# A change to a kernel

A Trainium2 kernel in Tile. Each change is traced through the code before it is run; then its result is given, and at the end why.

## The inputs

From the reference program:

~~~python
D_MODEL = 2048
BATCH = 1
SEQ = 512
DEPTH = 1
CHUNK = 64
Q_BLOCK = 128
EPS = 1e-6
CONV_WIDTH = 1024
CONV_K = 3
MLA_HEADS = 16
Q_LORA = 512
KV_LORA = 512
QK_NOPE = 128
QK_ROPE = 64
V_HEAD = 128
MLA_WIDTH = MLA_HEADS * V_HEAD
ROPE_THETA = 10000.0
MEM_TOKENS = 256
MEM_HEADS = 4
MEM_HEAD_DIM = 256
MEM_WIDTH = MEM_HEADS * MEM_HEAD_DIM
IN_SPLITS = (
    CONV_WIDTH, CONV_WIDTH, CONV_WIDTH, CONV_WIDTH,
    Q_LORA, KV_LORA, QK_ROPE, MLA_WIDTH,
    MEM_WIDTH, MEM_WIDTH,
    D_MODEL, D_MODEL, D_MODEL,
)
IN_WIDTH = sum(IN_SPLITS)
kernel_name = "hybrid_conv_mla_memory_block"
_drawn_inputs = setup_inputs
def setup_inputs(seed: int = 0) -> dict:
    key = jax.random.key(seed)
    ks = jax.random.split(key, 24)
    f32 = jnp.float32
    def w(k, shape, fan_in):
        return jax.random.normal(k, shape, f32) * (fan_in ** -0.5)
    def gain(k, shape):
        return 1.0 + 0.02 * jax.random.normal(k, shape, f32)
    x = jax.random.normal(ks[0], (BATCH, SEQ, D_MODEL), f32)
    offsets = jax.random.randint(ks[1], (BATCH, 1), 0, 64, dtype=jnp.int32) * CHUNK
    positions = (offsets + jnp.arange(SEQ, dtype=jnp.int32)[None, :]).astype(jnp.int32)
    mem = jax.random.normal(ks[2], (BATCH, MEM_TOKENS, D_MODEL), f32)
    L = DEPTH
    return {
        "x": x,
        "positions": positions,
        "mem": mem,
        "norm_g": gain(ks[3], (L, D_MODEL)),
        "w_in": w(ks[4], (L, D_MODEL, IN_WIDTH), D_MODEL),
        "conv_w": w(ks[5], (L, CONV_K, CONV_WIDTH), CONV_K),
        "w_conv_out": w(ks[6], (L, CONV_WIDTH, D_MODEL), CONV_WIDTH),
        "mla_q_norm_g": gain(ks[7], (L, Q_LORA)),
        "w_uq": w(ks[8], (L, Q_LORA, MLA_HEADS * (QK_NOPE + QK_ROPE)), Q_LORA),
        "mla_kv_norm_g": gain(ks[9], (L, KV_LORA)),
        "w_ukv": w(ks[10], (L, KV_LORA, MLA_HEADS * (QK_NOPE + V_HEAD)), KV_LORA),
        "mla_qn_nope_g": gain(ks[11], (L, QK_NOPE)),
        "mla_qn_rope_g": gain(ks[12], (L, QK_ROPE)),
        "mla_kn_nope_g": gain(ks[13], (L, QK_NOPE)),
        "mla_kn_rope_g": gain(ks[14], (L, QK_ROPE)),
        "w_mla_out": w(ks[15], (L, MLA_WIDTH, D_MODEL), MLA_WIDTH),
        "mem_norm_g": gain(ks[16], (L, D_MODEL)),
        "w_mem_kv": w(ks[17], (L, D_MODEL, 2 * MEM_WIDTH), D_MODEL),
        "mem_qn_g": gain(ks[18], (L, MEM_HEAD_DIM)),
        "mem_kn_g": gain(ks[19], (L, MEM_HEAD_DIM)),
        "w_mem_out": w(ks[20], (L, MEM_WIDTH, D_MODEL), MEM_WIDTH),
        "w_o": w(ks[21], (L, D_MODEL, D_MODEL), D_MODEL),
    }
def setup_inputs(seed=0):
    import zlib
    import numpy as np
    out = dict(_drawn_inputs(seed))
    spreads = {}
    factors = {'norm_g': 4.709,
     'mla_q_norm_g': 42.467,
     'mla_kv_norm_g': 50.678,
     'mla_qn_nope_g': 48.624,
     'mla_qn_rope_g': 64.0,
     'mla_kn_nope_g': 49.142,
     'mla_kn_rope_g': 64.0,
     'mem_norm_g': 43.198,
     'mem_qn_g': 44.11,
     'mem_kn_g': 46.175}
    for name, (base, spread) in spreads.items():
        noise = np.random.default_rng([zlib.crc32(name.encode()), seed]).standard_normal(out[name].shape)
        drawn = base * np.exp(spread * noise) if base else spread * noise
        out[name] = __import__('jax').numpy.asarray(drawn.astype(out[name].dtype))
    for name, factor in factors.items():
        out[name] = (out[name] * factor).astype(out[name].dtype)
    return out
~~~

## The kernel

This version passes the check below. Parts that the changes do not touch are left out, as marked.

~~~python
from collections import defaultdict
from contextlib import ExitStack
import numpy as np
import concourse.bacc as bacc
import concourse.bass as bass
import concourse.tile as tile
from concourse import mybir
from concourse.bass_utils import run_bass_kernel_spmd
F32 = mybir.dt.float32
F32R = mybir.dt.float32r
I32 = mybir.dt.int32
AF = mybir.ActivationFunctionType
ALU = mybir.AluOpType
AX = mybir.AxisListType
P = 128
S = 512
D = 2048
KB = D // P
NTB = S // P
HS = S // 2
# ... lines 21 to 28 left out
KC = 2
# ... lines 30 to 39 left out
def parts_of(value, bits, n):
    out = []
    for _ in range(n):
# ... lines 43 to 53 left out
class Lines:
    def __init__(self, pool, small, name):
        self.pool, self.small, self.name = pool, small, name
    def tile(self, shape, dtype, name, tag=None, **kw):
        n = 4 * int(np.prod(shape[1:]))
        if n < LINE:
            return self.small.tile(shape, dtype, name=name, tag=tag or f"{self.name}_{name}",
# ... lines 61 to 66 left out
def body(ctx, tc, a, out):
    nc = tc.nc
    act, vec, pool = nc.scalar, nc.vector, nc.gpsimd
    small = ctx.enter_context(tc.tile_pool(name="small", bufs=1))
    def open_pool(name, side="left", bufs=1):
        es = ExitStack()
        p = es.enter_context(tc.tile_pool(name=name, bufs=bufs, side=side, reuse_waits="tile"))
        return Lines(p, small, name), es.close
    const = Lines(ctx.enter_context(tc.tile_pool(name="const", bufs=1)), small, "const")
    wpool = Lines(ctx.enter_context(tc.tile_pool(name="wts", bufs=2)), small, "wts")
    small.tile([P, SMALL_FILL], F32, name="fill")
# ... lines 78 to 91 stand in the diff
            vec.tensor_tensor(out=lo, in0=src, in1=r32(hi), op=ALU.subtract)
        else:
            vec.scalar_tensor_tensor(out=lo, in0=src, scalar=g, in1=r32(hi),
                                     op0=ALU.mult, op1=ALU.subtract)
    def load_w(src, n, cut=False):
        raw = wpool.tile([P, KC, 512], F32, tag="raw", name="raw", bufs=4)
        raw = raw.rearrange("p k n -> p (k n)")[:, :KC * n]
        step = n if cut else KC * n
        for c in range(0, KC * n, step):
            nc.sync.dma_start(raw[:, c:c + step], src[:, c:c + step])
        return raw
    def weights(raw, n, cut=False):
        hi = wpool.tile([P, KC, 512], F32R, tag="whi", name="whi")
# ... lines 105 to 117 left out
    def dense(src, n, xT, mode, tag, nblk=4):
        banks = [bank(tag) for _ in range(nblk)]
        for _ in dense_steps(banks, src, n, xT, mode):
            pass
        return banks
    def dense_steps(banks, src, n, xT, mode, before=None, nk=None, fine=False, cut=False, ahead=()):
        raws = {}
        nblk, nch = len(banks), (nk or len(xT)) // KC
        for c in range(nch):
            if c in ahead:
                raws.update({i: load_w(src[i], n) for i in ahead if i not in raws})
            if before is not None:
                before(c)
            raw = raws[c] if c in raws else load_w(src[c], n, cut and c == 0)
# ... lines 132 to 135 left out
            for done, (i, k) in enumerate(order, 1):
                x = xT[c * KC + k]
                st, sp = c == 0 and k == 0, c == nch - 1 and k == KC - 1
# ... lines 139 to 150 left out
        vec.tensor_scalar(out=t, in0=ss, scalar1=scale, scalar2=eps, op0=ALU.mult, op1=ALU.add)
        pool.tensor_tensor(out=r, in0=t, in1=mhalf[:, :n], op=ALU.pow)
        return r
    def transpose4(src, tag="aux"):
# ... lines 155 to 204 left out
        vec.tensor_scalar(out=v, in0=b[:, :2], scalar1=1.0 / D, scalar2=EPS, op0=ALU.mult, op1=ALU.add)
        pool.tensor_tensor(out=mr, in0=v, in1=mhalf[:, :2], op=ALU.pow)
        vec.tensor_scalar(out=me, in0=v, scalar1=EPS, scalar2=None, op0=ALU.mult)
# ... lines 208 to 218 left out
    def make_hT():
# ... lines 220 to 225 left out
        rows = pst.tile([P, NTB, P], F32, name="xrows")
# ... lines 227 to 230 left out
        for k in range(KB):
            t = pht.tile([P, 2, S], F32R, tag="hT", name="hT", bufs=KB + 1)
            xs = pst.tile([P, S], F32, tag="xs", name="xs", bufs=2)
# ... lines 234 to 241 left out
    for grp in range(4):
        banks = [bank("acc") for _ in range(2)]
        for c, _ in enumerate(dense_steps(banks, a["w_mem_kv"][grp], 512, mT, "T", nk=KB, cut=grp == 0,
                                          before=memory_chunk if grp == 0 else None)):
# ... lines 246 to 286 left out
    for _ in making:
# ... lines 288 to 308 left out
        vec.tensor_scalar(out=ang[:, i, :], in0=invf, scalar1=pos_f[:, i:i + 1], scalar2=None, op0=ALU.mult)
# ... lines 310 to 317 left out
        vec.tensor_scalar(out=o, in0=i, scalar1=inv, scalar2=MAGIC, op0=ALU.mult, op1=ALU.add)
        vec.tensor_scalar(out=o, in0=o, scalar1=-MAGIC, scalar2=None, op0=ALU.add)
    def less(o, i, n, c):
        vec.scalar_tensor_tensor(out=o, in0=n, scalar=-c, in1=i, op0=ALU.mult, op1=ALU.add)
# ... lines 322 to 334 left out
    vec.tensor_scalar(out=ang, in0=ang, scalar1=3.1415925, scalar2=-3.1415925, op0=ALU.min, op1=ALU.max)
# ... lines 336 to 339 left out
    vec.tensor_tensor(out=cs, in0=cs, in1=cs, op=ALU.mult)
    vec.tensor_scalar(out=cs, in0=cs, scalar1=-2.0, scalar2=1.0, op0=ALU.mult, op1=ALU.add)
    for n, (nm, p) in enumerate((("q", pc), ("k", pcr))):
# ... lines 343 to 359 left out
        res = [block()[1] for _ in range(4)]
# ... lines 361 to 365 left out
    def latent(banks, src, n, mode="T"):
        for _ in dense_steps(banks, src, n, hT, mode):
# ... lines 368 to 376 left out
    banks = [bank("acc") for _ in range(NTB)]
    for _ in latent(banks, a["w_ckv0"], 288):
# ... lines 379 to 391 left out
    banks = [bank("aux") for _ in range(NTB)]
    for _ in latent(banks, a["w_ckv1"], 288):
# ... lines 394 to 400 left out
        vec.tensor_tensor(out=s2[:, 0:1], in0=css[i][:, 0:1], in1=css[i][:, 1:2], op=ALU.add)
        vec.tensor_scalar(out=s2[:, 0:1], in0=s2[:, 0:1], scalar1=1.0 / 8.0, scalar2=None, op0=ALU.mult)
# ... lines 403 to 405 left out
        vec.tensor_scalar(out=e, in0=s2[:, 0:1], scalar1=1.0 / 64, scalar2=EPS, op0=ALU.mult, op1=ALU.add)
        vec.tensor_scalar(out=e, in0=e, scalar1=EPS, scalar2=None, op0=ALU.mult)
        kscale.append((r[:, 0:1], e))
        vec.tensor_scalar(out=krn[:, i, :], in0=b[:, 224:288], scalar1=r[:, 1:2], scalar2=None, op0=ALU.mult)
    def rotate(eng, src, ta, tb, ct, st):
        lo_, hi_ = slice(0, HALF), slice(HALF, 64)
        eng.tensor_tensor(out=ta, in0=src, in1=ct, op=ALU.mult)
        eng.tensor_tensor(out=tb[..., lo_], in0=src[..., hi_], in1=st[..., lo_], op=ALU.mult)
        eng.tensor_tensor(out=tb[..., hi_], in0=src[..., lo_], in1=st[..., hi_], op=ALU.mult)
# ... lines 415 to 428 left out
    def query_latent():
        acc = None
        for f, b in enumerate(banks_q):
# ... lines 432 to 434 left out
            if acc is None:
                acc = sq
# ... lines 437 to 441 left out
        vec.tensor_scalar(out=qe, in0=b[:, :NTB], scalar1=1.0 / 512, scalar2=EPS, op0=ALU.mult, op1=ALU.add)
        vec.tensor_scalar(out=qe, in0=qe, scalar1=EPS, scalar2=None, op0=ALU.mult)
# ... lines 444 to 447 left out
    def project(grp, res, vbank):
# ... lines 449 to 451 left out
        banks = [bank(vbank) for _ in range(NTB)]
# ... lines 453 to 474 left out
        banks = [bank("acc") for _ in range(NTB)]
# ... lines 476 to 492 left out
        vec.tensor_tensor(out=qd, in0=qa, in1=qb, op=ALU.add)
    res0 = []
    first = project(0, res0, "aux")
# ... lines 496 to 513 left out
    def attend(head, h, qrb, kn, vs, qn, qd):
# ... lines 515 to 531 left out
        ps = []
# ... lines 533 to 594 left out
    for grp in range(NG):
# ... lines 596 to 617 left out
    for _ in pj:
        pass
    class Chunk:
        def __init__(self, us, prep, mm, lead=2, pre=None):
# ... lines 622 to 625 left out
    plan, at, phases = [], defaultdict(list), defaultdict(list)
    todo, spare, force, patient = [], [], set(), set()
    now, seq = [-3], [0]
    def later(delay, us, fn):
        seq[0] += 1
        todo.append((now[0] + delay, seq[0], us, fn))
    room_of = {"y": 4, "r0": 1, "r1": 1, "m": 8}
    used = defaultdict(int)
    def when(c, tag, fn):
        def hook():
            if used[tag] >= room_of[tag]:
                when(now[0] + 1, tag, fn)
            else:
                used[tag] += 1
                fn()
        at[c].append(hook)
# ... lines 642 to 654 left out
            return k, wpool.tile([P, KC, 512], dtype, tag="raw", name=name, bufs=4)
        return k, psw.tile([P, KC, 512], dtype, tag="raw", name=name, bufs=6)
# ... lines 657 to 666 left out
    def drive():
        n, npre, nprep, room = len(plan), 0, 0, 0.0
        for c in range(-3, n + 6):
# ... lines 670 to 674 left out
            while npre < n and npre - plan[npre].first <= c:
                if plan[npre].pre is not None:
                    plan[npre].pre()
                    room -= 1.22
                npre += 1
            while nprep < n and nprep - plan[nprep].lead <= c:
                plan[nprep].prep()
# ... lines 682 to 685 left out
            while True:
                t = next((t for t in sorted(todo) if t[0] <= c and getattr(t[3], "by", n + 9) <= c), None)
                if t is None:
                    t = min(todo, default=None)
                    if t is None or t[0] > c or not getattr(t[3], "ready", lambda: True)():
# ... lines 691 to 700 left out
            if 0 <= c < n:
                plan[c].mm()
                for delay, cost, fn in plan[c].done:
                    later(1 + delay, cost, fn)
# ... lines 705 to 708 left out
    def piece(fn, *tiles, by=None):
        def run_():
            fn()
        run_.ready = lambda: all(t() is not None for t in tiles)
        if by is not None:
            run_.by = by
        return run_
    psw = pres = ppq = None
    npart = [0]
    def parts_tile():
        p = wpool
        if psw is not None:
            p = wpool if npart[0] % 3 < 2 else psw
            npart[0] += 1
# ... lines 723 to 738 stand in the diff
            hold = {}
            def load(hold=hold, c=c):
                t = take_raw("W")[1].rearrange("p k n -> p (k n)")
                nc.sync.dma_start(t, src[c])
                hold["raw"] = t
            def prep(hold=hold):
                hi, lo = parts_tile()
                split(hold["raw"], hi, lo)
                raws_free.append("W")
# ... lines 748 to 754 stand in the diff
                        cols = slice(i * P, (i + 1) * P)
                        x, w = xs(c * kc + k), (hi[:, k], lo[:, k])
                        s, m = (w, x) if mode == "F" else (x, w)
                        mm3(banks[i], (s[0][:, cols], s[1][:, cols]), m,
                            c == 0 and k == 0, c == nch - 1 and k == kc - 1)
            k = Chunk(5.44, prep, mm, lead)
            when_raw(max(-3, k.index - early), 1, "W", load)
        return first, banks
    PRODUCTS = (("P1", "X", "00"), ("P7", "Y", "T3"), ("P5", "Z", "T1"), ("P6", "W", "T2"),
# ... lines 764 to 768 left out
    def block_group(src, tokens, consume, loads=(-8, -7, -3, -2), add=None, halves=False):
        first = len(plan)
        w, kinds, bk, sc = {}, {}, {}, {}
        loaded = [0, 2, 4, 1, 3, 5, 6, 7] if halves else list(range(8))
        def load():
            for _ in range(2):
# ... lines 775 to 777 left out
                nc.sync.dma_start(w[i], src[i])
        def done_raw(*idx):
            raws_free.extend(kinds[i] for i in idx)
        for d in loads:
            when_raw(max(-3, first + d), 2, None, load)
        def results(name):
            def u():
                sc["u"] = pres.tile([P, S], F32, tag="u", name="u")
                act.activation(sc["u"], bk["X"], AF.Copy)
            def v():
                sc["v"] = pres.tile([P, S], F32, tag="v", name="v")
                act.activation(sc["v"], bk["Y"], AF.Copy)
            def c11():
                used["r1"] += 1
                sc["r1"] = pres.tile([P, 2, S], F32, tag="r1", name="r1")
                vec.tensor_tensor(out=sc["r1"][:, :, HS:], in0=pair(sc["u"]), in1=pair(sc["v"]), op=ALU.add)
            def c00():
                used["r0"] += 1
                sc["r0"] = pres.tile([P, 2, S], F32, tag="r0", name="r0")
                if add is None:
                    act.activation(sc["r0"][:, :, :HS], pair(bk["X"]), AF.Copy)
                else:
                    for nb in range(2):
                        vec.tensor_tensor(out=sc["r0"][:, nb, :HS], in0=bk["X"][:, nb * HS:(nb + 1) * HS],
                                          in1=add[nb][:, :HS], op=ALU.add)
            def c10():
                vec.tensor_tensor(out=sc["r1"][:, :, :HS], in0=pair(bk["Y"]), in1=pair(sc["u"]), op=ALU.add)
            def c01():
                vec.tensor_tensor(out=sc["r0"][:, :, HS:], in0=pair(bk["Z"]), in1=pair(sc["u"]), op=ALU.add)
            def add_u():
                for nb in range(2):
                    cols = slice(nb * HS, (nb + 1) * HS)
                    vec.tensor_tensor(out=sc["u"][:, cols], in0=sc["u"][:, cols], in1=add[nb][:, HS:], op=ALU.add)
# ... lines 811 to 817 left out
            more = [(0, 0.84, add_u), (0, 1.38, add_1)] if add is not None else []
            return {
                "P1": [(0, 0, u)], "P7": [(0, 0, v)],
                "P5": [(0, 0.69, lambda: vec.tensor_tensor(out=sc["v"], in0=bk["Z"], in1=sc["v"], op=ALU.add))],
                "P6": [(0, 0.69, lambda: vec.tensor_tensor(out=sc["u"], in0=bk["W"], in1=sc["u"], op=ALU.add)),
                       (0, 0.69, c11)],
                "P2": [(0, 0 if add is None else 0.84, c00)],
                "P4": [(0, 0.69, c10)] + more + last(consume(1, lambda: sc["r1"]), "r1"),
                "P3": [(0, 0.69, c01)] + last(consume(0, lambda: sc["r0"]), "r0")}[name]
        for n, ch in HALVES_ORDER if halves else PLAIN_ORDER:
                name, bn, xn = PRODUCTS[n]
                hold = {}
                def pre(name=name, ch=ch, hold=hold):
# ... lines 831 to 834 left out
                    else:
                        hold["s"] = o = w01 if name == "P5" else w00
                        i0, i1, op = {"P5": lambda: (w01, w[4 + ch], ALU.add), "P6": lambda: (w01, w00, ALU.subtract),
                                      "P3": lambda: (w[6 + ch], w00, ALU.subtract)}[name]()
                        vec.tensor_tensor(out=o, in0=i0, in1=i1, op=op)
                        done_raw(*{"P3": (6 + ch,)}.get(name, ()))
                def prep(name=name, ch=ch, hold=hold):
                    src_ = hold["s"] if "s" in hold else w[{"P1": 0, "P4": 4, "P2": 6}[name] + ch]
                    hi, lo = parts_tile()
                    split(src_, hi, lo)
                    done_raw(*{"P5": (2 + ch,), "P4": (4 + ch,), "P3": (ch,)}.get(name, ()))
                    hold["w"] = tuple(t.rearrange("p (k n) -> p k n", k=4) for t in (hi, lo))
# ... lines 847 to 855 stand in the diff
                        cols = slice(nb * P, (nb + 1) * P)
                        for kp in range(4):
                            mm3(o, (hi[:, kp, cols], lo[:, kp, cols]), tokens[4 * ch + kp][xn],
                                opens and nb == 0 and kp == 0, ch == 1 and kp == 3, True)
                k = Chunk(2.88, prep, mm, 2, pre if name in ("P7", "P5", "P6", "P3") else None)
# ... lines 861 to 867 stand in the diff
            kinds[i], t = take_raw()
            w[i] = t.rearrange("p k n -> p (k n)")
            nc.sync.dma_start(w[i], src[i])
        order = list(opening)
        order += [(name, ch) for ch in range(len(opening) // 4, 4) for name in ("P1", "P7", "P5", "P6")]
        order += [("P4", ch) for ch in range(4)]
        order += [(name, ch) for ch in range(4) for name in ("P2", "P3")]
        for i, (name, ch) in enumerate(order):
            b = ("P1", "P7", "P5", "P2").index(name) if name in ("P1", "P7", "P5", "P2") else None
            if b is not None:
                d = max(i - (0, 1, 1, 0)[b] - early, -3 if early < 6 else -9)
                when_raw(max(-3, first + d), 1, None, lambda i=4 * b + ch: load(i))
        def after(name):
            def u():
                used["r0"] += 1
                sc["u"] = pres.tile([P, 2, S], F32, tag="r0", name="u2")
                for tb in range(2):
                    act.activation(sc["u"][:, tb], bk["X"][tb], AF.Copy)
            def v():
                used["r1"] += 1
                sc["v"] = pres.tile([P, 2, S], F32, tag="r1", name="v2")
                for tb in range(2):
                    act.activation(sc["v"][:, tb], bk["Y"][tb], AF.Copy)
            def add(o, i0, i1):
                return [(0, 0.69, piece(lambda tb=tb: vec.tensor_tensor(out=o(tb), in0=i0(tb), in1=i1(tb), op=ALU.add),
                                        by=len(plan) + 9 if i0 is su else end + 1)) for tb in range(2)]
            end = first + max(i for i, (n, _) in enumerate(order) if n == name)
            su, sv = (lambda tb: sc["u"][:, tb]), (lambda tb: sc["v"][:, tb])
            ps = lambda n: lambda tb: bk[n][tb]
            return {"P1": lambda: [(0, 0, piece(u, by=end + 1))], "P7": lambda: [(0, 0, piece(v, by=end + 1))],
                    "P5": lambda: add(sv, ps("Z"), sv),
                    "P6": lambda: add(su, ps("W"), su) + add(sv, su, sv) + results("11", sv, None, None),
                    "P4": lambda: results("10", None, ps("Y"), su),
                    "P2": lambda: results("00", None, ps("X"), None),
                    "P3": lambda: results("01", su, ps("Z"), su)}[name]()
        for name, ch in order:
            bn, xn = {n: (b, x) for n, b, x in PRODUCTS}[name]
            hold = {}
            def pre(name=name, ch=ch, hold=hold):
# ... lines 907 to 910 left out
                else:
                    hold["s"] = o = w01 if name == "P5" else w00
                    i0, i1, op = {"P5": lambda: (w01, w[8 + ch], ALU.add), "P6": lambda: (w01, w00, ALU.subtract),
                                  "P3": lambda: (w[12 + ch], w00, ALU.subtract)}[name]()
                    vec.tensor_tensor(out=o, in0=i0, in1=i1, op=op)
            def prep(name=name, ch=ch, hold=hold):
                src_ = hold["s"] if "s" in hold else w[{"P1": 0, "P4": 8, "P2": 12}[name] + ch]
                hi, lo = parts_tile()
                split(src_, hi, lo)
                raws_free.extend(kinds[i] for i in {"P5": (4 + ch,), "P4": (8 + ch,), "P3": (ch, 12 + ch)}.get(name, ()))
                hold["w"] = tuple(t.rearrange("p (k n) -> p k n", k=KC) for t in (hi, lo))
# ... lines 922 to 931 stand in the diff
                    for k in range(KC):
                        x = tokens[KC * ch + k][xn]
                        mm3(bk[bn][tb], (x[0][:, cols], x[1][:, cols]), tuple(t[:, k] for t in hold["w"]),
# ... lines 935 to 939 left out
    def operands(b0, b1, f):
        d = {"00": (b0[:, 0, :HS], b0[:, 1, :HS]), "T1": (b0[:, 0, HS:], b0[:, 1, HS:]),
             "T3": (f[:, 0, 0], f[:, 1, 0]), "T2": (f[:, 0, 1], f[:, 1, 1]), "T4": (f[:, 0, 2], f[:, 1, 2])}
        if b1 is not None:
            d.update({"10": (b1[:, 0, :HS], b1[:, 1, :HS]), "11": (b1[:, 0, HS:], b1[:, 1, HS:])})
        return d
    pf = None
    def f_tile(p):
        return pf.tile([P, 2, 3, HS], F32R, name=f"f{p}")
    def sums_of(e, o, t1, then=lambda: None):
        t = pres.tile([P, S], F32, tag="u", name="t32")
        t4 = pres.tile([P, HS], F32, tag="v", name="t4", bufs=1)
        vec.tensor_tensor(out=t[:, :HS], in0=o[:, HS:], in1=e[:, HS:], op=ALU.subtract)
        vec.tensor_tensor(out=t1, in0=e[:, HS:], in1=e[:, :HS], op=ALU.subtract)
        vec.tensor_tensor(out=t[:, HS:], in0=t[:, :HS], in1=e[:, :HS], op=ALU.add)
        then()
        vec.tensor_tensor(out=t4, in0=o[:, :HS], in1=t[:, HS:], op=ALU.subtract)
# ... lines 957 to 960 left out
    def build(p, tokens, eo, tag):
        hd = {}
        def sums():
            e, o = hd["eo"] = eo()
            t = hd["t"] = pres.tile([P, S], F32, tag="u", name="t32")
            vec.tensor_tensor(out=t[:, :HS], in0=o[:, HS:], in1=e[:, HS:], op=ALU.subtract)
            vec.tensor_tensor(out=e[:, HS:], in0=e[:, HS:], in1=e[:, :HS], op=ALU.subtract)
            vec.tensor_tensor(out=t[:, HS:], in0=t[:, :HS], in1=e[:, :HS], op=ALU.add)
        def evens():
            hd["f"] = f_tile(p)
            hd["b0"] = block()[0]
            tokens[p] = operands(hd["b0"], None, hd["f"])
            split(hd["eo"][0], hd["b0"][:, 0], hd["b0"][:, 1])
        def forms():
            t4 = pres.tile([P, HS], F32, tag="v", name="t4", bufs=1)
            vec.tensor_tensor(out=t4, in0=hd["eo"][1][:, :HS], in1=hd["t"][:, HS:], op=ALU.subtract)
            split_sums(hd["t"], t4, hd["f"])
        def odds():
            b1 = pht.tile([P, 2, S], F32R, name=f"hU{p + 8}")
            tokens[p] = operands(hd["b0"], b1, hd["f"])
            split(hd["eo"][1], b1[:, 0], b1[:, 1])
            freed(tag)
        return [(1.26, sums), (0.69, evens), (1.53, forms), (0.69, odds)]
    adram = dram.tile([32, P, S], F32, name="adram")
# ... lines 985 to 993 stand in the diff
    def query_parts(grp, banks):
        def one(i):
            h, f = divmod(i, 2)
# ... lines 997 to 999 left out
            split(banks[i], hi, lo, g(G_MQ + f))
            hd["q"].append((hi, lo))
            sq = ppq.tile([P, S], F32, tag=f"sq{f}", name=f"sq{f}", bufs=2)
            act.activation(sq, banks[i], AF.Square)
# ... lines 1004 to 1008 left out
    def query_scales(grp):
        b = bank("aux")
# ... lines 1011 to 1016 left out
        vec.tensor_scalar(out=rs, in0=r, scalar1=MEM_SCALE, scalar2=None, op0=ALU.mult)
        for h in range(2):
            heads[2 * grp + h]["rs"] = rs[:, 4 * h:4 * h + 4]
    def head_scores(head):
# ... lines 1021 to 1023 left out
        for i2 in range(2):
            sb = bank("aux")
# ... lines 1026 to 1031 left out
        def softmax(i2):
# ... lines 1033 to 1035 left out
            nm = ppq.tile([P, 2], F32, tag="nm", name="nm", bufs=2)
            vec.scalar_tensor_tensor(out=nm, in0=mx, scalar=-1.0, in1=rs, op0=ALU.mult, op1=ALU.mult)
# ... lines 1038 to 1049 left out
    def head_turn(head):
# ... lines 1051 to 1053 left out
        def parts_(j):
            hi = ppq.tile([P, S], F32R, tag=f"ph{j}", name=f"ph{j}")
            lo = ppq.tile([P, S], F32R, tag=f"pl{j}", name=f"pl{j}")
            split(bs[j], hi, lo)
            hd["pt"].append((hi, lo))
# ... lines 1059 to 1061 left out
        hd, (grp, h) = heads[head], divmod(head, 2)
# ... lines 1063 to 1083 left out
        for piece in pieces:
            later(*piece)
    at[0].append(lambda: take(query_parts(0, banks_m)))
    _, banks_q = plain_group(a["w_memq"][1], 8, KC, 512, lambda k: hT[k], lead=1, tag="acc")
    plan[7].done = query_parts(1, banks_q)
    attention(0, 0)
    def take_memz(first, banks, grp):
        ys = []
# ... lines 1092 to 1095 left out
        def gate(i):
# ... lines 1097 to 1103 left out
    first, banks_z0 = plain_group(a["w_memz"][0], 8, KC, 512, lambda k: hT[k], lead=1, tag="acc")
# ... lines 1105 to 1116 left out
    first, banks_z1 = plain_group(a["w_memz"][1], 8, KC, 512, lambda k: hT[k])
    plan[first].lead = 1
    take_memz(first, banks_z1, 1)
    tx = [None] * 8
    t1s = {}
    def x_forms(p):
# ... lines 1123 to 1148 left out
        def parts_():
            split_sums(*hold["t"], hold["f"])
# ... lines 1151 to 1194 left out
    def mlaz_group(grp, first):
        ys = {}
        def load(i):
            ys[i] = y_tile(ydram[4 * grp + i])
        for i in (2, 3, 0, 1):
            when(first + 6, "y", lambda i=i: load(i))
        def gate(r, nb, i):
            vec.tensor_tensor(out=r[:, nb], in0=r[:, nb], in1=ys[i], op=ALU.mult)
            freed("y")
        def consume(half, r):
            out_ = []
            for nb in range(2):
                i = 2 * half + nb
                out_ += [(1, 0, lambda nb=nb: act.activation(r()[:, nb], r()[:, nb], AF.Silu)),
                         (1, 0.69, lambda nb=nb, i=i: gate(r(), nb, i)),
                         (3, 0, lambda nb=nb, i=i: nc.scalar.dma_start(adram[16 + 4 * grp + i], r()[:, nb]))]
            return out_
        return consume
    def gate_group(j0):
        def consume(half, r):
            out_ = []
            for nb in range(2):
                out_ += [(1, 0, lambda nb=nb: act.activation(r()[:, nb], r()[:, nb], AF.Sigmoid)),
                         (2, 0, lambda nb=nb: nc.scalar.dma_start(gdram[j0 + 2 * half + nb], r()[:, nb]))]
            return out_
        return consume
    def rows(j, name, tb):
        return 4 * (2 * j + int(name[0])) + 2 * int(name[1]) + tb
    def gate_rows(n0, grp):
        first = len(plan)
        def results(name, o, i0, i1):
            ts = {}
            def made(tb):
                if o is not None:
                    vec.tensor_tensor(out=o(tb), in0=i0(tb), in1=i1(tb), op=ALU.add) if i0 is not None else None
                    ts[tb] = o(tb)
                    return
                used["y"] += 1
                ts[tb] = pres.tile([P, S], F32, tag="y", name="gy", bufs=4)
                if i1 is None:
                    act.activation(ts[tb], i0(tb), AF.Sigmoid)
                else:
                    vec.tensor_tensor(out=ts[tb], in0=i0(tb), in1=i1(tb), op=ALU.add)
            def sigmoid(tb):
                act.activation(ts[tb], ts[tb], AF.Sigmoid)
            def store(tb):
                nc.scalar.dma_start(gdram[n0 + rows(grp, name, tb)], ts[tb])
                if o is None:
# ... lines 1243 to 1249 stand in the diff
        return results
    AFTER_PLAIN = (-3, -2, -1, 0)
    for cb in range(8):
        if cb == 0:
            block_group(a["w_conv"][cb], tx, conv_group(cb), AFTER_PLAIN, halves=True)
        else:
            block_group(a["w_conv"][cb], tx, conv_group(cb))
    for grp in range(4):
        block_group(a["w_mlaz"][grp], tx, mlaz_group(grp, len(plan)))
    for grp in range(4):
# ... lines 1260 to 1266 stand in the diff
        def load(c):
            t = take_raw("W", "araw")[1]
            for k in range(KC):
                nc.sync.dma_start(t[:, k], adram[n0 + KC * c + k])
            raws[c] = t
        def parts_(n):
            if n < 2:
                t = psw.tile([P, KC, 512], F32R, tag="s3", name="act", bufs=2)
            else:
                t = take_raw("p", "act", F32R)[1]
            split(raws[n // KC][:, n % KC], t[:, 0], t[:, 1])
            if n % KC == KC - 1:
                raws_free.append("W")
            acts.append((t[:, 0], t[:, 1]))
        for c in range(4):
# ... lines 1282 to 1294 stand in the diff
            at[g0 + nch].append(lambda: acts_done(j, nch))
        def acts_done(j, nch):
            if j + 4 >= 16 and nch == 4 or j == 14:
                raws_free.extend("p" * 6)
        for grp in range(4):
            if grp < 3 or halves is None:
# ... lines 1301 to 1307 stand in the diff
            nc.scalar.dma_start(mdram[j], sg())
            freed("y")
        return [(0, 0.69, piece(lambda: vec.tensor_tensor(out=sg(), in0=b(), in1=sg(), op=ALU.mult), sg)),
                (1, 0, store)]
    first = projection(a["w_mem_out"], 0, 0, mem_result, mode="T")
    ta = [None] * 8
    for p in range(8):
        def load(p=p):
            eo = pres.tile([P, 2, S], F32, tag=f"r{p % 2}", name="eo")
            for i in range(2):
                nc.sync.dma_start(eo[:, i], adram[16 + p + 8 * i])
            spare.extend(build(p, ta, lambda: (eo[:, 0], eo[:, 1]), f"r{p % 2}"))
        when(first + 3 + 3 * p // 2, f"r{p % 2}", load)
    at[len(plan)].append(flush_spare)
    def mla_rows(grp):
# ... lines 1323 to 1335 stand in the diff
                def sums(tb=tb):
                    t = o(tb) if inx else i0(tb)
                    vec.tensor_tensor(out=t, in0=i0(tb), in1=i1(tb), op=ALU.add)
                def gate(tb=tb):
                    t = ys[name, tb, 0]
                    vec.tensor_tensor(out=o(tb) if inx else t, in0=o(tb) if inx else i0(tb), in1=t, op=ALU.mult)
                    if inx:
                        freed("y")
                def merge(tb=tb):
                    t = o(tb) if inx else ys[name, tb, 0]
                    vec.tensor_tensor(out=t, in0=t, in1=ys[name, tb, 1], op=ALU.add)
# ... lines 1347 to 1364 stand in the diff
    TIMES, FORMS = (5, 5, 8, 8, 12, 12, 14, 16), (7, 7, 10, 10, 14, 14, 16, 20)
    def conv_result(j, b, sg):
        p = j // 2
        m = lambda: ms[p][:, j % 2] if p in ms else None
        def add():
            nc.gpsimd.dma_start(out=m(), in_=sg(), accum_op=ALU.add)
            freed("y")
        need = conv_first + 16 + 4 * (p // 2)
        out_ = [(TIMES[p], 0.69, piece(lambda: vec.tensor_tensor(out=sg(), in0=b(), in1=sg(), op=ALU.mult), sg,
                                       by=conv_first + TIMES[p] + 1)),
                (TIMES[p], 0, piece(add, m, by=conv_first + TIMES[p] + 1))]
        if j % 2:
            for n, (cost, fn) in enumerate(build(p, to, lambda: (ms[p][:, 0], ms[p][:, 1]), "r1" if p == 7 else "m")):
                out_ += [(FORMS[p], cost, piece(fn, by=need + n // 3))]
        return out_
    ASKED, TURNED = (0, 3, 7, 11), (3, 7, 10, 13)
    def turn_sums(n):
        hold, bs = [], []
        def ask():
            for i in range(2):
                t = r32(f_tile(2 * n + i))
                for q in range(2):
                    v = t[:, q].rearrange("p a t -> p (a t)")[:, :S]
# ... lines 1388 to 1396 stand in the diff
                later(0, 0, piece(lambda f=f: copy(f), by=first + TURNED[n]))
        def copy(f):
            p = 2 * n + f // 2
            if f % 2 == 0:
# ... lines 1401 to 1408 left out
        phases[first + TURNED[n]].append(turn)
    conv_first = first = len(plan)
    projection(a["w_conv_out"], 8, 16, conv_result, a["w_conv_last"], GATES)
    for n in range(4):
        turn_sums(n)
    def out_group(grp, early):
        first = len(plan)
# ... lines 1416 to 1422 stand in the diff
        def results(name, o, i0, i1):
            n, t = int(name[0]), int(name[1])
            y = lambda tb: xs.get((name, tb))
            inx = o is not None
            def add(a0, a1, tb):
                vec.tensor_tensor(out=o(tb) if inx else y(tb), in0=a0(tb), in1=a1(tb), op=ALU.add)
            def store(tb, eng):
                eng.dma_start(out[2 * t + tb][:, 1024 * grp + 512 * n:1024 * grp + 512 * (n + 1)],
                              o(tb) if inx else y(tb))
                if not inx:
                    freed("y")
            out_ = []
            for tb in range(2):
                x = lambda tb=tb: y(tb)
                if name == "11":
# ... lines 1438 to 1440 left out
                    out_ += [(0, 0.69, piece(fn, x))]
                elif name == "01":
                    out_ += [(0, 0.69, piece(lambda tb=tb: add(i0, i1, tb), by=first + 28))]
                else:
                    out_ += [(0, 0.69, piece(lambda tb=tb: add(i0, y, tb), x,
                                             by=first + (27 if name == "00" else 20)))]
                    if i1 is not None:
                        out_ += [(0, 0.69, lambda tb=tb: add(y, i1, tb))]
            if name == "10":
                def ahead(tb):
                    ux = lambda: xs["01", tb]
                    vec.tensor_tensor(out=i1(tb), in0=i1(tb), in1=ux(), op=ALU.add)
                    freed("y")
                out_ += [(4, 0.69, piece(lambda tb=tb: ahead(tb), lambda tb=tb: xs.get(("01", tb)))) for tb in range(2)]
            end = grp == 1 and name in ("00", "01")
            for tb in range(2):
                out_ += [(0 if end else 2, 0, lambda tb=tb: store(tb, nc.sync if end and tb else nc.scalar))]
            if inx:
# ... lines 1459 to 1465 stand in the diff
    out_group(1, 6)
    with tc.manual_schedule(engines={mybir.EngineType.Activation, mybir.EngineType.DVE, mybir.EngineType.PE,
                                     mybir.EngineType.Pool}):
# ... lines 1469 to 1482 left out
def two_by_two(w, cols, near=False):
# ... lines 1484 to 1486 left out
    w = w.reshape(2, 2, 4, P, 2, HS)
    w = np.stack([w[k, :, :, :, n] for k, n in ((0, 0), (0, 1), (1, 1), (1, 0))])
    return np.ascontiguousarray(w.transpose(0, 1, 3, 2, 4)).reshape(8, P, 4 * HS)
# ... lines 1490 to 1548 left out
~~~

## The check

Each version is built for the chip and then run in the instruction-level simulator with its race detector on. The run must end, and the outputs must be finite and agree with the reference within bounds. A version can fail by a data race, a semaphore race, a deadlock, NaN or inf, wrong values, a read of memory that it has not written, or a refusal by the build. The simulator fills memory that was never written with NaN and refuses most reads of bytes that still belong to an earlier tile. Tile gives a tile its slot at its first write; tiles of one tag take their slots in the order in which the code first writes them, while other ready work may be reordered; a deadlock over slots is found when the kernel is built.

## Change 1, to the kernel above

~~~diff
--- before.py
+++ after.py
@@ -78,14 +78,10 @@
     top = ctx.enter_context(tc.tile_pool(name="top", bufs=1, side="right"))
     top.tile([P, TOP_FILL], F32, name="topfill")
     dram = ctx.enter_context(tc.tile_pool(name="dram", bufs=1, space=bass.MemoryType.DRAM))
-    psum = ctx.enter_context(tc.tile_pool(name="ps", bufs=2, space=bass.MemoryType.PSUM))
+    psum = ctx.enter_context(tc.tile_pool(name="ps", bufs=4, space=bass.MemoryType.PSUM))
     ctx.enter_context(tc.manual_schedule(engines={mybir.EngineType.SP}))
-    turns = defaultdict(int)
-    def bank_of(tag):
+    def bank(tag):
         return psum.tile([P, 512], F32, tag=tag, name=tag)
-    def bank(tag):
-        turns[tag] += 1
-        return bank_of(f"{tag}{turns[tag] % 2}")
     def split(src, hi, lo, g=None):
         act.activation(hi, src, AF.Copy, scale=1.0 if g is None else g)
         if g is None:
@@ -723,16 +719,11 @@
         hi, lo = (p.tile([P, KC, 512], F32R, tag=t, name=t, bufs=2 if p is wpool else 1).rearrange(
             "p k n -> p (k n)") for t in ("whi", "wlo"))
         return hi, lo
-    pairs = ["aux0", "aux1", "acc0", "acc1"]
-    def take_pairs(n):
-        t = pairs[:n]
-        pairs[:] = pairs[n:] + t
-        return t
-    def next_banks(n=4, tag=None):
-        if tag is not None:
-            return [bank(tag) for _ in range(n)]
-        return [bank_of(t) for t in take_pairs(n // 2) for _ in range(2)]
-    def plain_group(src, nch, kc, n, xs, early=4, lead=2, tag=None, mode="F"):
+    tags = [0]
+    def next_tag():
+        tags[0] += 1
+        return ("aux", "acc")[tags[0] % 2], ("acc", "aux")[tags[0] % 2]
+    def plain_group(src, nch, kc, n, xs, early=4, lead=2, tag=None, mode="F", turn=True):
         banks = []
         first = len(plan)
         for c in range(nch):
@@ -748,7 +739,8 @@
                 hold["w"] = tuple(t.rearrange("p (k n) -> p k n", k=kc) for t in (hi, lo))
             def mm(hold=hold, c=c):
                 if c == 0:
-                    banks.extend(next_banks(n // P if mode == "F" else NTB, tag))
+                    t = tag or (next_tag()[0] if turn else ("aux", "acc")[tags[0] % 2])
+                    banks.extend(bank(t) for _ in range(n // P if mode == "F" else NTB))
                 hi, lo = hold["w"]
                 for i in range(len(banks)):
                     for k in range(kc):
@@ -847,9 +839,9 @@
                 def mm(ch=ch, bn=bn, xn=xn, hold=hold):
                     opens = bn not in bk
                     if not bk:
-                        bk["pairs"] = take_pairs(2)
+                        bk["tag"] = next_tag()[0]
                     if opens:
-                        bk[bn] = bank_of(bk["pairs"]["XYZW".index(bn) // 2])
+                        bk[bn] = bank(bk["tag"])
                     hi, lo = hold["w"]
                     for nb in range(2):
                         o = bk[bn][:, nb * HS:(nb + 1) * HS]
@@ -861,7 +853,7 @@
                 if ch:
                     k.done = results(name)
         return first
-    def block_group_t(src, tokens, results, early=6, opening=()):
+    def block_group_t(src, tokens, results, early=6, opening=(), again=False):
         first = len(plan)
         w, kinds, bk, sc = {}, {}, {}, {}
         def load(i):
@@ -922,10 +914,12 @@
             def mm(name=name, ch=ch, bn=bn, xn=xn, hold=hold):
                 opens = bn not in bk
                 if not bk:
-                    bk["pairs"] = take_pairs(4)
-                    pairs[:] = [bk["pairs"][i] for i in (3, 1, 0, 2)]
+                    t, o = next_tag()
+                    bk["tags"] = dict(zip("XWYZ", (t, t, o, o)))
+                    if not again:
+                        tags[0] += 1
                 if opens:
-                    bk[bn] = [bank_of(bk["pairs"]["XYZW".index(bn)]) for _ in range(2)]
+                    bk[bn] = [bank(bk["tags"][bn]) for _ in range(2)]
                 last = name in ("P2", "P3", "P4", "P6")
                 for tb in range(2):
                     cols = slice(tb * P, (tb + 1) * P)
@@ -985,9 +979,9 @@
     gdram = dram.tile([48, P, S], F32, name="gdram")
     mdram = dram.tile([KB, P, S], F32, name="mdram")
     mydram = dram.tile([8, P, S], F32, name="mydram")
-    def y_tile(src):
+    def y_tile(src, eng=nc.sync):
         t = pres.tile([P, S], F32, tag="y", name="y", bufs=4)
-        nc.sync.dma_start(t, src)
+        eng.dma_start(t, src)
         return t
     ppq, close_q = open_pool("memq", "left")
     heads = {}
@@ -1243,7 +1237,7 @@
                     freed("y")
                 elif tb:
                     freed({"11": "r1", "01": "r0"}[name])
-            out_ = [(0, 0 if i1 is None else 0.69, piece(lambda tb=tb: made(tb), by=first + 29)) for tb in range(2)]
+            out_ = [(0, 0 if i1 is None else 0.69, piece(lambda tb=tb: made(tb), by=first + (27 if name == "00" else 28))) for tb in range(2)]
             if not (o is None and i1 is None):
                 out_ += [(1, 0, lambda tb=tb: sigmoid(tb)) for tb in range(2)]
             return out_ + [(2, 0, lambda tb=tb: store(tb)) for tb in range(2)]
@@ -1260,7 +1254,7 @@
         block_group(a["w_gconv"][grp], tx, gate_group(16 + 4 * grp))
     for n, nm in ((0, "w_gmem"), (2, "w_gmla")):
         for grp in range(2):
-            block_group_t(a[nm][grp], tx, gate_rows(16 * n, grp))
+            block_group_t(a[nm][grp], tx, gate_rows(16 * n, grp), again=n == 0 or grp == 0)
     def projection(weights_, n0, gate, result, halves=None, gates=None, mode="F"):
         first = len(plan)
         acts, raws = [], {}
@@ -1282,13 +1276,14 @@
             when_raw(first + (-4, -2, 0, 1)[c], 1, "W", lambda c=c: load(c))
             for k in range(KC):
                 at[first + (-2, -1, 1, 2)[c]].append(
-                    lambda n=KC * c + k: later(0, 0.69, piece(lambda: parts_(n), lambda: raws.get(n // KC))))
-        def group(src, nch, kc, n, j):
-            g0, banks = plain_group(src, nch, kc, n, lambda k: acts[k], early=3, mode=mode)
+                    lambda n=KC * c + k: later(0, 0.69, piece(lambda: parts_(n), lambda: raws.get(n // KC),
+                                                              by=first + n // KC - 1)))
+        def group(src, nch, kc, n, j, turn=True):
+            g0, banks = plain_group(src, nch, kc, n, lambda k: acts[k], early=3, mode=mode, turn=turn)
             sgs = []
             for i in range(n // P):
                 c = g0 + nch - 2 if gates is None else first + gates[(j + i) // 2]
-                when(c, "y", lambda i=i: sgs.append(y_tile(gdram[gate + j + i])))
+                when(c, "y", lambda i=i: sgs.append(y_tile(gdram[gate + j + i], pool)))
             plan[-1].done = [(d if gates is None else d - (g0 + nch - first), us, fn) for i in range(n // P)
                              for d, us, fn in result(j + i, lambda i=i: banks[i],
                                                      lambda i=i: sgs[i] if i < len(sgs) else None)]
@@ -1301,7 +1296,7 @@
                 group(weights_[grp], 4, KC, 512, 4 * grp)
             else:
                 for i in range(2):
-                    group(halves[i], 2, 4, HS, 12 + 2 * i)
+                    group(halves[i], 2, 4, HS, 12 + 2 * i, i == 0)
         return first
     def mem_result(j, b, sg):
         def store():
@@ -1323,13 +1318,13 @@
         first = len(plan)
         ys = {}
         def load(name, tb, k):
-            ys[name, tb, k] = y_tile((mdram if k else gdram[32:])[rows(grp, name, tb)])
+            ys[name, tb, k] = y_tile((mdram if k else gdram[32:])[rows(grp, name, tb)], pool)
         in_turn("y", [(first + c, lambda name=name, tb=tb, k=k: load(name, tb, k))
                       for c, name in ((12, "11"), (16, "10"), (20, "00"), (24, "01"))
                       for k in range(2) for tb in range(2)])
         def results(name, o, i0, i1):
             y = lambda tb, k: (lambda: ys.get((name, tb, k)))
-            end = first + {"11": 20, "10": 28, "00": 29, "01": 30}[name]
+            end = first + {"11": 20, "10": 28, "00": 27, "01": 28}[name]
             inx = o is not None
             out_ = []
             for tb in range(2):
@@ -1347,18 +1342,19 @@
                     freed("y")
                 if i1 is not None:
                     out_.append((0, 0.69, piece(sums, by=end)))
-                out_ += [(0, 0.69, piece(gate, y(tb, 0), **({} if inx else dict(by=end)))),
-                         (0, 0.69, piece(merge, y(tb, 1)))]
+                d = 3 if name == "01" else 0
+                out_ += [(d, 0.69, piece(gate, y(tb, 0), **({} if inx else dict(by=end)))),
+                         (d, 0.69, piece(merge, y(tb, 1)))]
             def store(tb):
                 nc.scalar.dma_start(mdram[rows(grp, name, tb)], o(tb) if inx else ys[name, tb, 0])
                 if not inx:
                     freed("y")
                 elif tb:
                     freed({"11": "r1", "01": "r0"}[name])
-            return out_ + [(3, 0, lambda tb=tb: store(tb)) for tb in range(2)]
+            return out_ + [(6 if name == "01" else 3, 0, lambda tb=tb: store(tb)) for tb in range(2)]
         return results
     for grp in range(2):
-        block_group_t(a["w_mla_out"][grp], ta, mla_rows(grp), 6 if grp else 5)
+        block_group_t(a["w_mla_out"][grp], ta, mla_rows(grp), 6 if grp else 5, again=grp == 0)
     to = [None] * 8
     ms = {}
     GATES = (4, 4, 7, 7, 10, 12, 13, 14)
@@ -1388,9 +1384,9 @@
                     nc.sync.dma_start(v, mdram[4 * n + 2 * i + q])
                     hold.append(v)
         def turn():
-            spot = 1 if n == 3 else 0
+            t = ("aux", "acc")[(tags[0] + 1) % 2]
             for f in range(4):
-                b = bank_of(pairs[spot + f // 2])
+                b = bank(t)
                 for i in range(NTB):
                     nc.tensor.transpose(out=b[:, i * P:(i + 1) * P], in_=hold[i][:, f * P:(f + 1) * P], identity=ident)
                 bs.append(b)
@@ -1416,7 +1412,7 @@
         xs = {}
         def load(name, tb):
             n, t = int(name[0]), int(name[1])
-            xs[name, tb] = y_tile(a["xrow"][2 * t + tb][:, 1024 * grp + 512 * n:1024 * grp + 512 * (n + 1)])
+            xs[name, tb] = y_tile(a["xrow"][2 * t + tb][:, 1024 * grp + 512 * n:1024 * grp + 512 * (n + 1)], pool)
         for c, name in ((9, "11"), (13, "10"), (18, "00"), (20, "01")):
             for tb in range(2):
                 when(first + c, "y", lambda name=name, tb=tb: load(name, tb))
@@ -1459,7 +1455,7 @@
                 out_ += [(0 if end else 2, 0, lambda: freed({"11": "r1", "01": "r0"}[name]))]
             return out_
         opening = [(name, ch) for names in (("P1",), ("P7",), ("P5", "P6")) for ch in range(3) for name in names]
-        block_group_t(a["w_o"][grp], to, results, early, () if grp else opening)
+        block_group_t(a["w_o"][grp], to, results, early, () if grp else opening, again=grp == 0)
     start = len(plan)
     patient.update(range(start - 4, start + 12))
     out_group(0, 5)
~~~

### Trace

1. The hunks, in order.
 - `psum` goes from `bufs=2` to `bufs=4`. `bank_of` and `turns` go, so tags aux0/aux1/acc0/acc1 become aux/acc.
 - `pairs`, `take_pairs` and `next_banks` are replaced by `tags` and `next_tag`. `plain_group` gains `turn`.
 - `plain_group.mm` and `block_group.mm` take one tag for four banks.
 - `block_group_t` gains `again` and maps X,W to one tag and Y,Z to the other.
 - `y_tile` gains `eng`. Loads in `group`, `mla_rows` and `out_group` move to `pool`.
 - `by` changes in `gate_rows`, `mla_rows` and `parts_`. Delays change for "01" in `mla_rows`.
 - `turn` takes the tag opposite the current one. Callers pass `again` and `turn`.

2. PSUM space. Before: four tags of 2 banks, 8 banks. After: aux 4 and acc 4, 8 banks. Each tile is `[P, 512]` F32, 2048 bytes, one bank. The Trainium skill's PSUM page gives 8 banks of 2 KiB per partition, so the pool fits exactly.

3. Names. `bank` is defined before its users. Outside the old `bank` itself, `bank_of` was called in `next_banks`, `block_group`, `block_group_t` and `turn`, and all four are rewritten. `pairs` was used in the same places. In `block_group_t`, `opens = bn not in bk` is evaluated before `bk["tags"]` is stored, and "tags" is no bank name. `zip("XWYZ", (t, t, o, o))` covers every bank. In `y_tile`, `eng=nc.sync` is bound at definition, and `pool` is `nc.gpsimd` from `act, vec, pool = ...`.

4. First trips of `next_tag`. `tags[0]` starts at 0. Query group 1 and memz 0 pass `tag="acc"` and do not count. memz 1 has no tag, so the count becomes 1 and the tag is acc. Question: does acc then hold memz 0 beyond capacity? memz 1 wants four banks right after memz 0's eight chunks, so memz 0's banks must be read by then. The gate lines of `take_memz` are left out. Query group 1 to memz 0 was the same succession on acc before, while attention keeps using aux. Nothing printed gives a later reader.

5. Block groups. The first takes count 2 (aux), then acc, aux, and so on. There are 8 + 4 + 4 = 16 groups, counts 2 to 17, the last on acc. X, Y, Z and W are four banks of one tag, and the same tag returns two groups later. The readers (`u`, `v`, the adds of P5 and P6, `c00`, `c10`, `c01`) are queued one chunk after their product, so a whole group lies between. Closes.

6. First transposed group: count 18, t = aux, o = acc. With no `opening`, chunk 0 opens X (2 aux), 1 Y (2 acc), 2 Z (2 acc), 3 W (2 aux). acc belonged to the last block group, whose final results are queued for chunk 0. `drive` works the queue before `plan[c].mm()`, so they can be emitted ahead of Y at chunk 1. The budget lines of `drive` are left out. The margin is narrower than before, when X and Y both opened on the older pairs, but no printed line places a reader later.

7. Middle groups. With `again=True`, count 19 gives t = acc, o = aux. The new X and W go where the old Y and Z were; the new Y and Z go where X and W were. P4 ends at index 19, P2 at 26, P3 at 27. Old Y's results are queued for 20 and old W's for 16, so each tag has two banks done early. "00" is queued at 27 and now forced by `first + 27`; "01" is queued and forced at 28, chunk 0 of the next group. New Z opens at chunk 2, after both. The tightened `by` values match the mapping.

8. A group without `again`. Count 21 (acc) adds one, to 22, so the memory projection takes 23, acc: the old X and W. It needs four acc banks at its chunk 0, index 28. X was read by the forced piece at 27. Its second group takes aux at chunk 4, after Z's reader at 28. Groups run 23 to 26: acc, aux, acc, aux.

9. The first `mla_out` group takes 27: X,W acc and Y,Z aux. aux holds the last memory group, whose `mem_result` products are queued for chunk 0 at 0.69 each, four of them. Y opens at chunk 1 with two banks. A delay of these pieces past Z's opening would hang PE against DVE; each waits only for its `sgs` entry, loaded from `g0 + nch - 2`, two chunks earlier. The load is traced into the order before its consumer, so the printed schedule puts the reads first, subject to the omitted budget.

10. Second `mla_out`: count 28, aux/acc, then 29. The convolution projection takes 30 aux, 31 acc, 32 aux, 33 acc for both halves, since `turn` is `i == 0`; two halves of two banks make four.
 - Turn at 3: count 30, tag acc, with Z read at chunk 0 (`sums`, `by=end`, 28).
 - Turn at 7: count 31, tag aux, with group 0 read at 5.
 - Turn at 10: acc, group 1 read at 8.
 - Turn at 13: count 33, aux, group 2 read at 12 and forced by 13.
 Copies carry `by=first + TURNED[n]`, so the next group gets its banks back.

11. `out_group` 0: count 34, X,W aux after turn 3; Y,Z acc. With `opening`, P7 starts at trip 3, index 19 counted from the projection, while the last half is read at 16 and forced by 17. `out_group` 1 takes 35 and flips the tags. Closes.

12. Could forced gates reach a missing y tile? In `mla_rows`, "00" is forced at 27 and indexes `ys[name, tb, 0]`. Its loads start at 20. The "10" merges run from 20 and its stores from 23, each freeing y before 27. "01" is `inx`, so its gate has no `by`; delay 3 puts gate and merge at 31, after the "00" stores at about 30 free slots. The store moves to delay 6, 34, still behind the merge in the queue's order. r0 is next taken by `u` after P1 of a later group, near 41.

13. Pool DMA. gdram, mdram and xrow are FP32 read into FP32 tiles of 128 partitions, no PSUM side. The skill's DMA page says that issuing engines share the 16 engines without ordering, so mdram's store by scalar and load by Pool need a semaphore; Tile derives it from the tile accesses. On Pool, a load may stall behind a slot, but `when` and `in_turn` emit it only after `freed("y")`. The accumulating DMA on the same queue reads an sg already emitted. No cycle appears.

14. `parts_` gets `by=first + n // KC - 1`, at the earliest -1 to 2 against loads queued at -4, -2, 0 and 1. For c = 2 the load is at 0 and the force at 1; for c = 3 at 1 and 2. A late raw slot would raise on `raws[...]`, but the loads precede by a chunk or more.

15. Weighing. Space, names, operands and DRAM order close. The riskiest access is Y's opening at chunk 1 on the tag of the preceding group, closed by results queued at chunk 0 ahead of `plan[c].mm()`, with the budget lines unseen. The tag parity, `again`, `turn` and the new `by` values agree at every transition, so the forecast is a pass, with a slot deadlock as the leading alternative.

Verdict before the run: it passes the check (chance of passing: 77 in 100).

### Result

The version deadlocked.

~~~text
DeadlockException: Deadlock detected!
Tile y_17916 (needed by I-17917, InstDMACopy from kernel.py::984) is waiting for a slot of tag 'y' (without tag= or offset=, a tile's tag is its name) of pool 'res' (bufs=4); all of that tag's slots are held by y_17598, y_17600, y_17602, y_17604.
Tile raw_17846 (needed by I-17847, InstDMACopy from kernel.py::862) is waiting for a slot of tag 'raw' (without tag= or offset=, a tile's tag is its name) of pool 'swts' (bufs=6); all of that tag's slots are held by raw_17680, raw_17682, raw_17743, raw_17745, raw_17768, raw_17825.
Tile aux_17729 (needed by I-17731, InstMatmult from kernel.py::111) is waiting for a slot of tag 'aux' (without tag= or offset=, a tile's tag is its name) of pool 'ps' (bufs=4); all of that tag's slots are held by aux_17514, aux_17515, aux_17709, aux_17710.
Tile whi_17748 (needed by I-17750, InstActivation from kernel.py::86) is waiting for a slot of tag 'whi' (without tag= or offset=, a tile's tag is its name) of pool 'swts' (bufs=1); all of that tag's slots are held by whi_17685.
If the tiles on a line above must be live at the same time, raise bufs= for their tag or give some of them another tag.
  line 1541, in kernel: with tile.TileContext(nc, schedule_with_timeline_sim=True) as tc, ExitStack() as ctx:
~~~

## Trying a fix

Step 9 named it: `aux_17729` is Z of the first `mla_out` group; `aux_17514` and `aux_17515` likely are the last memory group's unread banks. Their products trail `whi_17748`, blocked on `whi_17685`, likely Z's weights. A deadline must put all four reads ahead of Y.

~~~diff
--- before.py
+++ after.py
@@ -1303,5 +1303,6 @@
             nc.scalar.dma_start(mdram[j], sg())
             freed("y")
-        return [(0, 0.69, piece(lambda: vec.tensor_tensor(out=sg(), in0=b(), in1=sg(), op=ALU.mult), sg)),
+        return [(0, 0.69, piece(lambda: vec.tensor_tensor(out=sg(), in0=b(), in1=sg(), op=ALU.mult), sg,
+                                by=len(plan) + 1 if j >= 12 else None)),
                 (1, 0, store)]
     first = projection(a["w_mem_out"], 0, 0, mem_result, mode="T")
~~~

When `mem_result` runs, `len(plan)` is the next group's chunk 0, so all four products are emitted by chunk 1, before Y's matmuls and one chunk before Z opens. A forced piece skips the `sg` test, but the four `y` tiles are asked for at the last group's third chunk. The added risk is small; a later bank handover in the convolution projection or `out_group`, hidden until now, weighs more. Chance of passing: 73 in 100.

The patched version passed the check.

The pass bears out that an unforced read behind Z closed the knot; the patched version was not run on a chip. The `by` on rows 12 to 15 cures the order, keeps the change whole and gives up the budget's freedom to delay those four products. "A deadline must put all four reads ahead of Y" is too strong: two of the reads had already given Y its banks, and the other two need only come ahead of Z. That budget's lines are left out.

## Why change 1 failed

The deciding rule, from the message and the scheduled code, is that, in its own queue, a slot's last reader has to come ahead of any work that waits, directly or through another queue, for that slot. `getattr(t[3], "by", n + 9) <= c` cannot force a `piece` without `by`. Before the change, `take_pairs(4)` gave X and Y the two older pairs, and the last memory group's banks were wanted only by Z at chunk 2 and W at chunk 3.

On a chip. The build stops while the instructions are being ordered, so no program exists and nothing reaches a chip.

The trace in hindsight. Step 9 found the place and named the hang, then closed it with "the printed schedule puts the reads first, subject to the omitted budget". Its "each waits only for its `sgs` entry" is false, since such a piece must also come first in `todo`, and the y load's place in the order sets no latest chunk for the multiply. The printed selection loop shows the difference: a piece with `by` is taken without asking `ready` once it is due and its `by` has come, while one without goes through `min(todo)` and `ready`, and may slip past chunks. `mem_result` passed only `sg`, while the change was adding or tightening `by` in `gate_rows`, `mla_rows` and `parts_`.

Step 15 followed Y only and repeated the error: "results queued at chunk 0" is a due time, not an emission. Its claim that the new `by` values agree at every transition also fails here, since at this transition the readers have no `by`. Step 13's "No cycle appears" weighed only the DMA traffic and the slots of `y`; the message's wait on `y` is likely an effect of the larger knot, not part of its cause.

To carry over. When a change of bank tags makes a following group open a slot sooner, check for each last reader of that slot that the code fixes its emission ahead of the opening, for example by a forced deadline no later than the chunk that opens it; a due time in a work queue with a budget does not fix it.
